# A change to a kernel

A Trainium2 kernel in raw Bass. Each change is traced through the code before it is run; then its result is given, and at the end why.

## The inputs

From the reference program:

~~~python
D_MODEL = 1024
BATCH = 1
SEQ = 1024
DEPTH = 2
N_META = 16
D_MIX = 1024
FOURIER_HEADS = 4
FOURIER_HEAD_DIM = 64
D_FOURIER = FOURIER_HEADS * FOURIER_HEAD_DIM
POOL_WINDOWS = (2, 4, 8, 16)
N_POOL_GROUPS = 4
POOL_GROUP_DIM = 64
D_POOL = N_POOL_GROUPS * POOL_GROUP_DIM
MLA_HEADS = 4
QK_NOPE_DIM = 128
QK_ROPE_DIM = 64
V_HEAD_DIM = 128
D_ATTN = MLA_HEADS * V_HEAD_DIM
Q_LORA_RANK = 384
KV_LORA_RANK = 256
ROPE_THETA = 10000.0
QUERY_BLOCK = 128
NORM_EPS = 1e-6
IN_SIZES = (D_FOURIER, D_FOURIER, D_POOL, D_POOL, Q_LORA_RANK, KV_LORA_RANK, QK_ROPE_DIM, D_ATTN)
D_IN = 2 * D_FOURIER + 2 * D_POOL + Q_LORA_RANK + KV_LORA_RANK + QK_ROPE_DIM + D_ATTN
DEPTH_2 = 1
PLE_DIM = 256
N_BRANCHES = 4
BRANCH_WIDTH = D_MODEL // 4
HEAD_DIM = 64
N_HEADS = BRANCH_WIDTH // HEAD_DIM
S5_GROUP_CH = 16
S5_GROUPS = BRANCH_WIDTH // S5_GROUP_CH
S5_STATE = 64
RWKV_DECAY_LORA = 64
RWKV_AAA_LORA = 64
RWKV_GATE_LORA = 128
D_FF = 4 * D_MODEL
QBLOCK = 128
LN_EPS = 1e-5
def setup_inputs(seed=0):
    out = dict(first_inputs(seed))
    for name, value in second_inputs(seed + 1).items():
        if name != "x":
            out[name + "_2"] = value
    return out
def setup_inputs(seed=0):
    import zlib
    import numpy as np
    out = dict(_drawn_inputs(seed))
    spreads = {}
    factors = {'q_norm_w': 3.501, 'kv_norm_w': 2.747}
    for name, (base, spread) in spreads.items():
        noise = np.random.default_rng([zlib.crc32(name.encode()), seed]).standard_normal(out[name].shape)
        drawn = base * np.exp(spread * noise) if base else spread * noise
        out[name] = __import__('jax').numpy.asarray(drawn.astype(out[name].dtype))
    for name, factor in factors.items():
        out[name] = (out[name] * factor).astype(out[name].dtype)
    return out
~~~

## The kernel

This version passes the check below. Parts that the changes do not touch are left out, as marked.

~~~python
from contextlib import ExitStack, contextmanager
from functools import partial
import math
import numpy as np
import concourse.bass as bass
from concourse import mybir
F32 = mybir.dt.float32
I32 = mybir.dt.int32
FR = mybir.dt.float32r
ACT = mybir.ActivationFunctionType
ALU = mybir.AluOpType
AX = mybir.AxisListType.X
# ... lines 13 to 38 left out
class Core:
# ... lines 40 to 56 left out
    def place(self, name, shape, at, dt=F32):
        base = -(-self.nc.sbuf_base // 32) * 32
        with self.scope():
            if at > base:
                self.tensors += 1
                self.ctx.enter_context(self.nc.sbuf_tensor(f"fill_{self.tensors}", [P, (at - base) // 4], F32))
            assert -(-self.nc.sbuf_base // 32) * 32 == at
# ... lines 64 to 113 left out
        self.core, self.tiles, self.taken = core, tiles, 0
# ... lines 115 to 214 left out
        self.core, self.g, self.acc, self.hi, self.lo, self.nch, self.ch = core, g, acc, hi, lo, nch, ch
# ... lines 216 to 242 left out
class ScaledProducts:
    AHEAD = 4
    def __init__(self, core, n, hi, lo, src, scale, nch, ch, r, r_cols, rows, sq, follows):
        self.core, self.n, self.hi, self.lo, self.src, self.scale = core, n, hi, lo, src, scale
# ... lines 247 to 287 left out
    def scalar_start(self, act, ready):
        for k in range(KT):
            ready(act, k)
            self.core.nc.scalar.activation(self.hi(k), self.src(k), ACT.Copy, scale=self.scale(k)).then_inc(self.x_hi, 1)
            if k in self.squares:
                n = self.squares.index(k)
# ... lines 294 to 300 left out
        self.core.nc.vector.scalar_tensor_tensor(out=self.lo(k), in0=self.src(k), scalar=self.scale(k),
                                                 in1=self.hi(k).bitcast(F32), op0=ALU.mult, op1=ALU.subtract) \
# ... lines 303 to 483 left out
class PairedProducts:
# ... lines 485 to 492 left out
        self.core, self.io, self.hi, self.lo, self.w = core, io, hi, lo, core.weights
# ... lines 494 to 501 left out
        self.slots, self.before, last = [], [], {}
# ... lines 503 to 565 left out
    def scalar_weight(self, act, x):
        p, j = divmod(x, 7)
        if j in (self.S1, self.S3, self.S2, self.S4):
            act.wait_ge(self.w_sums, 4 * p + (self.S1, self.S3, self.S2, self.S4).index(j) + 1)
# ... lines 570 to 586 left out
    def tensor_pair(self, pe, p):
        nc = self.core.nc
        for j in range(7):
# ... lines 590 to 599 left out
            for kk in range(KT // 2):
# ... lines 601 to 603 left out
                if p == 0 and j in (self.S1, self.S3, self.S2, self.A22):
                    pe.wait_ge(self.t_lo_done, 4 * kk + (self.S1, self.S3, self.S2, self.A22).index(j) + 1)
# ... lines 606 to 652 left out
        self.core.nc.vector.scalar_tensor_tensor(out=self.quarter(p, i), in0=self.quarter(p, i), scalar=scale, in1=self.r[:, cols],
                                                 op0=ALU.mult, op1=ALU.mult).then_inc(self.step, 1)
    def vector_first(self, dve, p):
        before = self.STEPS * p
# ... lines 657 to 666 left out
        before = self.STEPS * p
# ... lines 668 to 853 left out
        self.core, self.io, self.hi, self.lo, self.r, self.stage = core, io, hi, lo, r, stage
# ... lines 855 to 1096 left out
        self.core, self.dve, self.slots, self.row_step, self.counts_in = core, dve, slots, row_step, counts_in
# ... lines 1098 to 1427 left out
(M_IDENT, M_HEADS, M_BEFORE, M_UPTO, M_LOW0, M_NEG_AFTER, M_NEG_FROM, M_KEY_BEFORE, M_LEVEL) = range(9)
# ... lines 1429 to 1477 left out
        self.core, self.io, self.gates, self.ybr, self.y_hi, self.y_lo = core, io, gates, ybr, y_hi, y_lo
# ... lines 1479 to 1492 left out
        core, nc, w, io = self.core, self.core.nc, self.core.weights, self.io
# ... lines 1494 to 1597 left out
def attention_branches(core, io, gates, masks, vecs, ybr):
# ... lines 1599 to 1617 left out
    count = HEADS2 * NQ2
# ... lines 1619 to 1641 left out
    with core.phase("at_f_in", "at_f_out", "at_fb0", "at_fb1", "at_qk0", "at_qk1", "at_v_in", "at_s5_in", "at_ones",
# ... lines 1643 to 1695 left out
        def _(pool):
            nc.gpsimd.memset(one[:], 1.0).then_inc(ones_set, 1)
            pool.wait_ge(ones_set, 1)
            for n, mask in enumerate((M_IDENT, M_NEG_FROM, M_NEG_AFTER)):
                nc.gpsimd.tensor_copy(exact[:, n, :], masks[:, mask, :]).then_inc(exact_set, 1)
# ... lines 1701 to 1873 left out
def rwkv_branch(core, io, gates, masks, vecs, ybr):
# ... lines 1875 to 1892 left out
    with core.phase("zeroed", "rw_diff", "rw_mix", "rw_act", "rw_prod", "rw_saved", "lora_in", "rw_kk", "rw_sq",
                    "rw_sums", "rw_sqrt", "rw_wide", "rw_spread", "rw_normed", "rw_decay", "rw_ones", "rw_step",
                    *[f"rw_in{m}" for m in range(8)]) as \
            (block, zeroed, diff, mixed, acted, prod, saved, lora_in, kk_ready, sq_ready, sums_done, sqrt_ready,
# ... lines 1897 to 1961 left out
        def _(act):
# ... lines 1963 to 1969 left out
            for n in range(6):
# ... lines 1971 to 1980 left out
                ins.then_inc(saved, 1)
                if kind == 0:
                    act.wait_ge(saved, n + 1)
# ... lines 1984 to 1992 left out
        def _(pe):
            def head_sums():
                pe.wait_ge(sq_ready, 1)
                for j in range(2):
                    for t in range(8):
                        at = 16 * j + 2 * t
                        last = nc.tensor.matmul(core.psum[:, 4, at:at + 2], sq[:, j, t * P:(t + 1) * P],
# ... lines 2000 to 2012 left out
            for n in range(6):
                kind, j = n // 2, n % 2
                rows = (slice(0, 64), slice(64, P), slice(0, P))[kind]
                if n >= 2:
                    pe.wait_ge(saved, n - 1)
# ... lines 2018 to 2135 left out
def rwkv_chunks(core, gates, masks, raw, xs, mids, state, ybr, rows_kept):
    nc = core.nc
    psum = core.psum
    count = T2 // P
# ... lines 2140 to 2143 left out
    more = core.sb("gram_more", [P, 2, 4, P])
    low = ybr[:, 0:4, :].rearrange("p a t -> p (a t)").rearrange("p (l h n) -> p l h n", l=2 + LEVELS - 1, h=4)
    low_halves = ybr[:, 0:4, :].rearrange("p a t -> p (a t)").rearrange("p (l x h n) -> p l x h n", l=8, x=2, h=4)
    halves_of = [slice(0, 64), slice(64, P)]
    crossed = [(slice(0, 64), slice(64, P)), (slice(64, P), slice(0, 64))]
    gram = ybr[:, 6:8, :].rearrange("p a t -> p (a t)").rearrange("p (i h n) -> p i h n", i=4, h=4)
    inv = xs[:, 6:8, :].rearrange("p a t -> p (a t)").rearrange("p (b m) -> p b m", b=2)
    def AT(c):
        return low[:, c % 2]
    def level(n):
        return low_halves[:, 1 + n, 0]
    def inverses(c):
        return inv[:, c % 2, 0:512].rearrange("p (i h n) -> p i h n", i=2, h=4)
    def whole(c):
        return inv[:, c % 2, 512:1024].rearrange("p (h n) -> p h n", h=4)
    def saved(c, i):
        return 6 * c + (1, 3, 4, 5, 6)[i]
    def kept(c, i):
        return more[:, i - 1] if c % 2 and i else gram[:, 3 * (c % 2) + i]
    def here(c):
        return slice(c * P, c * P + P)
    def there(c):
        return slice(c * P + 4, c * P + 4 + P)
    def r(c):
        return xs[:, 0:2, here(c)]
    def k(c):
        return xs[:, 2:4, here(c)]
    def v(c):
        return xs[:, 4:6, here(c)]
    def x(c):
        return raw[:, 0:2, there(c)]
    def b(c):
        return raw[:, 2:4, there(c)]
    def half(h, at=0):
        return slice(at + h * CH2, at + (h + 1) * CH2)
    def half_mask(i, rows):
        return masks[rows, i, rows].unsqueeze(1).broadcast_to([64, 4, 64])
    def half_ident():
        return ident[:].unsqueeze(1).broadcast_to([P, 4, 64])
    def grams_of(i):
        return psum[:, 6:8, 256 * (i % 2):256 * (i % 2) + 256].rearrange("p e (j n) -> p e j n", j=2)
    def by_halves(four_heads):
        return four_heads.rearrange("p (j e) n -> p e j n", e=2)
    def two_by_two(i):
        return masks[:, i, :].unsqueeze(1).unsqueeze(1).broadcast_to([P, 2, 2, P])
    def pair_banks(g):
        return psum[:, 2 * g:2 * g + 2, P:2 * P].rearrange("p x (h n) -> p x h n", h=2)
    with core.phase("c_zeroed", "c_diff", "c_exp", "c_scaled", "c_padded", "c_T", "c_Tsaved", "c_gram", "c_gsaved",
                    "c_level", "c_first", "c_y", "c_ysaved", "c_xy", "c_inv", "c_rhs", "c_rsaved", "c_u", "c_usaved",
                    "c_out", "c_osaved", "c_state", "c_stepped", "c_chain", "c_ident", "c_whole") as \
            (block, zeroed, diff_ready, exp_done, scaled_ready, padded_ready, T_done, T_saved, gram_done, gram_saved,
             level_ready, first_ready, y_done, y_saved, xy_done, inv_ready, rhs_done, rhs_saved, u_done, u_saved,
             out_done, out_saved, state_done, state_ready, dve_step, ident_ready, whole_ready):
        @block.scalar
        def _(act):
            def exponentials(h, i):
                rel, ld = raw[:, 6:8, half(h, 4)], raw[:, 4:6, half(h, 4)]
                if i == 0:
                    nc.scalar.activation(ybr[:, 4:6, half(h)], rel, ACT.Exp, scale=-1.0).then_inc(exp_done, 1)
                if i == 1:
                    act.wait_ge(diff_ready, h + 1)
                    nc.scalar.activation(ld, ld, ACT.Exp).then_inc(exp_done, 1)
                if i == 2:
                    act.wait_ge(exp_done, 3 * h + 1)
                    nc.scalar.activation(rel, rel, ACT.Exp).then_inc(exp_done, 1)
            act.wait_ge(rows_kept, 64)
            for i in range(3):
                exponentials(0, i)
            for c in range(-1, count + 1):
                for n in range(1, LEVELS):
                    if 0 <= c < count:
                        for g in range(2):
                            act.wait_ge(y_done, 24 * c + 4 * n + 2 * g - 2)
                            rows = slice(0, P) if n < LEVELS - 1 else halves_of[0]
                            nc.scalar.activation(XY[rows, 2 * g:2 * g + 2, :].rearrange("p h n -> p (h n)"),
                                                 psum[rows, 2 * g, 0:P], ACT.Copy).then_inc(y_saved, 1)
                    if c >= 1 and n == 1:
                        act.wait_ge(rhs_done, 2 * c)
                        nc.scalar.activation(rhs[:, 0, :], psum[:, 4, 0:256], ACT.Copy).then_inc(rhs_saved, 1)
                    if c >= 1 and n == 2:
# ... lines 2224 to 2230 stand in the diff
                        nc.scalar.activation(ybr[:, BR_RWKV:BR_RWKV + 2, here(c - 1)],
                                             psum[:, 4, 0:256].rearrange("p (j n) -> p j n", j=2), ACT.Copy) \
                            .then_inc(out_saved, 1)
                    if c == 0 and n <= 3:
# ... lines 2235 to 2240 stand in the diff
                        act.wait_ge(T_done, 2 * c + 4)
                        nc.scalar.activation(tm[:, (c + 1) % 2, 2].rearrange("p j n -> p (j n)"), psum[:, 7, 0:256],
                                             ACT.Copy).then_inc(T_saved, 1)
        @block.vector
        def _(dve):
            link = chain(dve, dve_step)
            def scale(h, i):
                now, old = half(h), half(h, 4)
                ins = None
                if i == 0:
                    dve.wait_ge(exp_done, 3 * h + 1)
                    ins = nc.vector.tensor_tensor(raw[:, 2:4, old], raw[:, 2:4, old], ybr[:, 4:6, now], ALU.mult)
                if i == 1:
                    ins = nc.vector.tensor_tensor(xs[:, 2:4, now], xs[:, 2:4, now], ybr[:, 4:6, now], ALU.mult)
                if i == 2:
                    dve.wait_ge(exp_done, 3 * h + 2)
                    ins = nc.vector.tensor_tensor(raw[:, 0:2, old], raw[:, 0:2, old], raw[:, 4:6, old], ALU.mult)
                if i == 3:
                    dve.wait_ge(exp_done, 3 * h + 3)
                    ins = nc.vector.tensor_tensor(xs[:, 0:2, now], xs[:, 0:2, now], raw[:, 6:8, old], ALU.mult)
                ins.then_inc(scaled_ready, 1)
            for h in range(2):
                nc.vector.tensor_tensor(raw[:, 4:6, half(h, 4)], raw[:, 6:8, half(h, 4)], raw[:, 4:6, half(h, 4)],
                                        ALU.subtract).then_inc(diff_ready, 1)
            gates.vector(dve)
            for i in range(4):
                scale(0, i)
            gates.vector(dve)
            for c in range(-1, count + 1):
                f = c + 1
                X, XT = inverses(f)[:, 0], inverses(f)[:, 1]
                for n in range(1, LEVELS):
                    if 0 <= c < count:
                        for g in range(2):
                            dve.wait_ge(xy_done, 24 * c + 4 * n + 2 * g - 2)
                            if n < LEVELS - 1:
                                both = inverses(c)[:, :, 2 * g:2 * g + 2, :]
                                nc.vector.tensor_tensor(both, both, pair_banks(g), ALU.subtract).then_inc(inv_ready, 1)
                            else:
                                nc.vector.tensor_scalar(whole(c)[0:64, 2 * g:2 * g + 2, 64:P], pair_banks(g)[0:64, 1],
                                                        -1.0, None, ALU.mult).then_inc(inv_ready, 1)
# ... lines 2282 to 2288 stand in the diff
                        if f == 0:
                            for rows in halves_of:
# ... lines 2291 to 2296 stand in the diff
                                                    .broadcast_to([64, 2, 2, 64]), ALU.mult).then_inc(gram_saved, 1)
                        dve.wait_ge(gram_saved, saved(f, 1))
                        for rows, other in crossed:
                            link(nc.vector.tensor_tensor(XT[other], AT(f)[rows, :, rows], half_mask(M_LEVEL, rows),
                                                         ALU.mult))
                    if 1 <= c < count and n == 3:
                        dve.wait_ge(state_done, 2 * c)
                        grown = rhs[:, 2, 0:P].rearrange("p (j n) -> p j n", j=2)
                        for rows in halves_of:
                            link(nc.vector.tensor_tensor(grown[rows], state[rows, :, rows],
                                                         psum[rows, 5, 0:P].rearrange("p (j n) -> p j n", j=2),
                                                         ALU.add))
                        for rows in halves_of:
                            nc.vector.tensor_tensor(state[rows, :, rows], grown[rows],
                                                    mids[rows, 2, :, c - 1:c].broadcast_to([64, 2, 64]), ALU.mult) \
                                .then_inc(state_ready, 1)
                    if f < count and n == 3:
                        if f == 0:
# ... lines 2315 to 2321 stand in the diff
                                .then_inc(gram_saved, 1)
        @block.gpsimd
        def _(pool):
            def widen(c):
                pool.wait_ge(inv_ready, 12 * c + 10)
                for rows, other in crossed:
                    nc.gpsimd.tensor_copy(whole(c)[rows, :, rows], inverses(c)[other, 1]).then_inc(whole_ready, 1)
            pool.wait_ge(gates.core.weights.split_done, gates.g0 + gates.split_next + 1)
            pool.wait_ge(rows_kept, 64)
            for f in range(count):
                pool.wait_ge(gram_saved, saved(f, 0))
                for n in range(1, LEVELS - 1):
                    if f:
                        pool.wait_ge(y_done, 24 * (f - 1) + 4 * n)
                    for rows in halves_of:
                        nc.gpsimd.tensor_tensor(level(n)[rows], AT(f)[rows, :, rows], half_mask(M_LEVEL + n, rows),
                                                ALU.mult).then_inc(level_ready, 1)
                if f:
                    widen(f - 1)
            widen(count - 1)
            pool.wait_ge(whole_ready, 2 * count)
        @block.tensor
        def _(pe):
            def grams(c, i):
                one, two = ((b(c), x(c)), (x(c), b(c)), (k(c), x(c)), (b(c), r(c)), (k(c), r(c)))[i]
                for j in range(2):
                    for e, rows in enumerate(halves_of):
                        last = nc.tensor.matmul(psum[:, 6 + e, 256 * (i % 2) + j * P:256 * (i % 2) + j * P + P],
                                                one[rows, j, :], two[rows, j, :], start=True, stop=True)
                        if j == 1:
                            last.then_inc(gram_done, 1)
            def start(c, step):
                if step == 0:
                    pe.wait_ge(scaled_ready, 4 if c < count // 2 else 8)
# ... lines 2356 to 2363 stand in the diff
                                                   masks[:, M_IDENT, :])
                    last.then_inc(T_done, 1)
# ... lines 2366 to 2376 stand in the diff
                time_major, GT, RBT, RKT = tm[:, c % 2], kept(c, 0), kept(c, 1), kept(c, 2)
                if step == 0:
                    pe.wait_ge(gram_saved, saved(c, 2))
                    pe.wait_ge(T_saved, 2 * c + 2)
                    if c:
                        pe.wait_ge(state_ready, 2 * c)
                        pe.wait_ge(out_saved, c)
                    for j in range(2):
                        for rows in halves_of:
                            nc.tensor.matmul(psum[rows, 4, j * P:(j + 1) * P], x(c)[:, j, rows], state[:, j, :],
                                             start=True, stop=False)
                        for e in range(2):
                            hd = 2 * j + e
                            for rows in halves_of:
                                last = nc.tensor.matmul(psum[rows, 4, hd * 64:(hd + 1) * 64], GT[:, hd, rows],
                                                        time_major[:, 2, j, e * 64:(e + 1) * 64],
                                                        start=False, stop=(e == 1))
                                if hd == 3:
                                    last.then_inc(rhs_done, 1)
                if step == 1:
                    pe.wait_ge(rhs_saved, c + 1)
                    pe.wait_ge(inv_ready, 12 * c + 12)
                    pe.wait_ge(whole_ready, 2 * c + 2)
                    pe.wait_ge(zeroed, min(c, 1) + 1)
                    for hd in range(4):
                        cols = slice(hd * 64, (hd + 1) * 64)
                        for rows in halves_of:
                            last = nc.tensor.matmul(psum[rows, 5, cols], whole(c)[:, hd, rows], rhs[:, 0, cols],
                                                    start=True, stop=True)
                            if hd == 3:
                                last.then_inc(u_done, 1)
                if step == 2:
                    pe.wait_ge(u_saved, c + 1)
                    pe.wait_ge(gram_saved, saved(c, 4))
                    for j in range(2):
                        for rows in halves_of:
                            nc.tensor.matmul(psum[rows, 4, j * P:(j + 1) * P], state[:, j, rows], r(c)[:, j, :],
                                             start=True, stop=False)
                        for e, rows in enumerate(halves_of):
                            hd = 2 * j + e
                            nc.tensor.matmul(psum[rows, 4, j * P:(j + 1) * P], rhs[:, 1, hd * 64:(hd + 1) * 64],
                                             RBT[:, hd, :], start=False, stop=False)
                        for e, rows in enumerate(halves_of):
                            last = nc.tensor.matmul(psum[rows, 4, j * P:(j + 1) * P], time_major[:, 2, j, rows],
# ... lines 2421 to 2426 stand in the diff
                                hd = 2 * j + e
                                nc.tensor.matmul(psum[rows, 5, j * 64:(j + 1) * 64], time_major[:, 0, j, rows],
                                                 rhs[:, 1, hd * 64:(hd + 1) * 64], start=True, stop=False)
                            for e, rows in enumerate(halves_of):
                                last = nc.tensor.matmul(psum[rows, 5, j * 64:(j + 1) * 64], time_major[:, 1, j, rows],
                                                        time_major[:, 2, j, rows], start=False, stop=True)
                                if j == 1:
                                    last.then_inc(state_done, 1)
            for n in range(2):
                gates.wait_read(pe, gates.piece // KT - 2 + n)
            for c in range(-1, count + 1):
                X, XT = inverses(c)[:, 0], inverses(c)[:, 1]
                f = c + 1
                for n in range(1, LEVELS):
                    if 0 <= c < count:
                        if n < LEVELS - 1:
                            pe.wait_ge(level_ready, 10 * c + 2 * n)
                        for g in range(2):
                            if n == 1:
                                pe.wait_ge(first_ready, 2 * c + 2)
                            else:
                                pe.wait_ge(inv_ready, 12 * c + 2 * n + g - 3)
                            for hd in (2 * g, 2 * g + 1):
                                to = slice(64 * (hd % 2), 64 * (hd % 2) + 64)
                                if n == LEVELS - 1:
                                    last = nc.tensor.matmul(psum[0:64, 2 * g, to], AT(c)[0:64, hd, 64:P], X[0:64, hd, :],
                                                            start=True, stop=True)
                                    continue
                                for rows, other in crossed:
                                    last = nc.tensor.matmul(psum[other, 2 * g, to], level(n)[rows, hd, :], X[rows, hd, :],
                                                            start=True, stop=True)
                                    if hd % 2:
# ... lines 2459 to 2466 stand in the diff
                            if n == 1 and c:
                                pe.wait_ge(inv_ready, 12 * c + g - 1)
                            to = pair_banks(g)
                            for e in range(2):
                                hd = 2 * g + e
                                if n == LEVELS - 1:
                                    last = nc.tensor.matmul(to[0:64, 1, e, :], XY[0:64, hd, :], XT[0:64, hd, :],
                                                            start=True, stop=True)
                                    continue
                                for rows, other in crossed:
                                    nc.tensor.matmul(to[other, 0, e, :], XT[rows, hd, :], XY[rows, hd, :],
                                                     start=True, stop=True)
                                    last = nc.tensor.matmul(to[rows, 1, e, :], XY[rows, hd, :], XT[rows, hd, :],
                                                            start=True, stop=True)
                                    if e:
# ... lines 2482 to 2489 stand in the diff
        self.core, self.ident = core, ident
        self.at = self.FIN_AT
        self.yg = self.home("s5_rows", [P, S5_G, P])
        self.fin = h_all[:, 5:7, 0:T2].rearrange("p a (t n) -> p a t n", t=8)
        assert self.at == self.SMALL_AT
        self.pw = self.home("s5_powers", [P, 2, SC + 1, 8])
        self.aw = self.home("s5_shift_powers", [P, 3, 7, 8])
        self.bb = self.home("s5_bbar", [P, 3, 8, S5_CH])
        self.at = self.SHORT_AT
        self.par = self.home("s5_par", [P, 3, 8])
        self.bc = self.home("s5_bc", [P, 4, 8, S5_CH])
        self.tmp = self.home("s5_tmp", [P, 16, 8])
        self.rnd = self.home("s5_round", [P, 8], I32)
        self.products = self.home("s5_products", [P, 2, 4 * 8])
        self.at = self.LATE_AT
        self.u = self.home("s5_u", [P, 2, T2])
        self.ug = self.home("s5_ug", [P, S5_G, NCH])
        self.kt = self.home("s5_scan_tmp", [P, 2, 2, T2])
        self.hout = self.home("s5_out", [P, 2, S5_G, (SC + 1) * S5_CH])
        self.glu = self.home("s5_glu", [P, 2, 2, P])
        self.scratch = h_all[:, 3, 0:T2].rearrange("p (a n) -> p a n", a=2)
    def home(self, name, shape, dt=F32):
        at = self.at
        self.at += -(-4 * math.prod(shape[1:]) // 64) * 64
        return self.core.place(name, shape, at, dt)
    SEMAPHORES = ("s5_dve", "s5_exp", "s5_ang", "s5_sin", "s5_par_in", "s5_bc_in", "s5_u_in",
                  "s5_out_made", "s5_out_cleared")
    def begin(self, semaphores):
        (self.stepped, self.exp_ready, self.ang_ready, self.sin_ready, self.par_in, self.bc_in,
         self.u_in, self.out_made, self.out_cleared) = semaphores
    def sync_parameters(self, sp, io):
        sp.dma_start(self.par[:], io["s5_par"]).then_inc(self.par_in, 16)
        sp.dma_start(self.bc[:], io["s5_bc"]).then_inc(self.bc_in, 16)
    def load_rows(self, act, io):
        for m in range(2):
            act.dma_start(self.u[:, m, :], io["proj2"][P_S5 + m]).then_inc(self.u_in, 16)
            for i in range(SC):
                act.dma_start(self.ug[S5_CH * i:S5_CH * (i + 1), 8 * m:8 * m + 8, :],
                             io["proj2"][P_S5 + m].rearrange("(g c) (i n) -> i c g n", g=8, i=SC)[i]) \
                    .then_inc(self.u_in, 16)
    def wait_rows(self, eng):
        eng.wait_ge(self.u_in, 16 * 2 * (SC + 1))
    def scalar_clear(self, act):
        for e in range(2):
            rows = slice(64 * e, 64 * e + 64)
            for part in range(2):
                out = self.hout[rows, part].rearrange("p (t e) n -> p t e n", e=2)[:, :, 1 - e, :]
                self.core.nc.scalar.activation(out, self.ident[rows, 0:1].unsqueeze(2).broadcast_to(out.shape), ACT.Copy,
                                               scale=0.0).then_inc(self.out_cleared, 1)
    def scalar_step(self, act):
        act.wait_ge(self.par_in, 16)
        self.core.nc.scalar.activation(self.tmp[:, 0, :], self.par[:, 2, :], ACT.Exp).then_inc(self.exp_ready, 1)
    def scalar_angle(self, act):
        nc, tmp = self.core.nc, self.tmp
        act.wait_ge(self.ang_ready, 1)
        nc.scalar.activation(tmp[:, 1, :], tmp[:, 1, :], ACT.Exp).then_inc(self.exp_ready, 1)
        nc.scalar.activation(tmp[:, 4, :], tmp[:, 2, :], ACT.Sin).then_inc(self.sin_ready, 1)
        nc.scalar.activation(tmp[:, 5, :], tmp[:, 2, :], ACT.Sin, scale=0.5).then_inc(self.sin_ready, 1)
    def vector(self, dve):
        nc = self.core.nc
        self.link = link = chain(dve, self.stepped)
        def tt(o, a, b_, op):
            link(nc.vector.tensor_tensor(o, a, b_, op))
        def ts(o, a, s1, s2, op0, op1=ALU.bypass):
            link(nc.vector.tensor_scalar(o, a, s1, s2, op0, op1) if s2 is not None
                 else nc.vector.tensor_scalar(o, a, s1, None, op0))
        self.tt, self.ts = tt, ts
    def cmul(self, out_re, out_im, ar, ai, br, bi, p, q):
        tt = self.tt
        tt(p, ar, br, ALU.mult)
        tt(q, ai, bi, ALU.mult)
        tt(p, p, q, ALU.subtract)
        tt(q, ar, bi, ALU.mult)
        tt(out_im, ai, br, ALU.mult)
        tt(out_im, out_im, q, ALU.add)
        return p
    def vector_angle(self, dve):
        nc, tt, ts, link, rnd = self.core.nc, self.tt, self.ts, self.link, self.rnd
        lre, lim = self.par[:, 0, :], self.par[:, 1, :]
        dt, mag, ang, turns, t1 = (self.tmp[:, i, :] for i in (0, 1, 2, 3, 10))
# ... lines 2570 to 2881 left out
def output_and_mlp(core, io, gates, ybr, r, vecs, ones, ident):
# ... lines 2883 to 2900 left out
    kept = [[core.place("w_kept", [P, KT, P], at + n * row, FR) for at in kept_at] for n in range(2)]
# ... lines 2902 to 3139 left out
        self.core, self.half, self.tiles, self.sm, self.bank = core, half, tiles, small, bank
# ... lines 3141 to 3240 left out
        self.core.nc.scalar.activation(self.x(k), self.x(k), ACT.Identity, bias=self.b(k), scale=self.g(k)) \
# ... lines 3242 to 3247 left out
class BlockMlp:
# ... lines 3249 to 3257 left out
    def __init__(self, core, io, x, x_hi, x_lo, hidden, total, r, values, firsts, norms, semaphores):
        self.core, self.io, self.x, self.x_hi, self.x_lo, self.hidden = core, io, x, x_hi, x_lo, hidden
# ... lines 3260 to 3285 left out
        self.act_ops, self.dve_ops, self.banks, self.before, latest = [0], [0], [], [], {4: None, 0: None, 2: None}
        for e, (half, kind, q, d, end) in enumerate(self.doubles):
# ... lines 3288 to 3303 left out
        self.last = self.chunks.index((1, 1, 0, 0, 0))
        self.last_double = self.doubles.index((1, 1, 0, 0, self.last + 3))
    def where(self, j):
        return self.chunks[j]
    def double(self, j):
        return next(e for end, e in sorted(self.ended.items()) if end >= j)
    def operand(self, j):
        half, second, q, pair, group = self.where(j)
        place = self.ORDERS[second].index(q)
# ... lines 3313 to 3378 left out
        return self.slot(self.core.weights.sums, j) if self.where(j)[2] in self.SUMS else self.raw[j % 3][:, 0:4]
# ... lines 3380 to 3500 left out
    def total_part(self, e, below, c):
        half, kind, q, d, end = self.doubles[e]
# ... lines 3503 to 3510 left out
        self.core.nc.scalar.activation(self.first_part(e, below, c), self.bank_pair(e), ACT.Copy, scale=scale) \
# ... lines 3512 to 3529 left out
    def value(self, pe, m):
        e = self.doubles.index((0, 2, None, m, None))
# ... lines 3532 to 3537 left out
    def make(self, block):
        nc, core, w = self.core.nc, self.core, self.core.weights
        before, after = self.firsts
# ... lines 3541 to 3605 left out
        def _(pe):
            for j in range(self.n):
# ... lines 3608 to 3612 left out
                if j == self.chunks.index((0, 1, 0, 0, 0)):
# ... lines 3614 to 3637 left out
        def _(act):
# ... lines 3639 to 3642 left out
            def squared(e, below, c):
                half, kind, q, d, end = self.doubles[e]
# ... lines 3645 to 3655 left out
            for j in range(self.n):
                e = self.ended.get(j - 2)
                half, kind, q, d, end = self.doubles[e or 0]
# ... lines 3659 to 3666 left out
                half, kind, q, d, end = self.doubles[e or 0]
# ... lines 3668 to 3750 left out
        def _(dve):
# ... lines 3752 to 3775 left out
            def gate_values(m):
                part = self.total[:, m, :]
                e = self.doubles.index((0, 2, None, m, None))
# ... lines 3779 to 3781 left out
            def gated_sum(m):
                part = self.total[:, m, :]
                e = self.doubles.index((0, 2, None, m, None))
# ... lines 3785 to 3795 left out
            for j in range(self.n):
# ... lines 3797 to 3799 left out
                half, kind, q, d, end = self.doubles[e or 0]
# ... lines 3801 to 3827 left out
                half, kind, q, d, end = self.doubles[e or 0]
# ... lines 3829 to 3837 left out
                if j == self.chunks.index((0, 1, 0, 0, 0)):
# ... lines 3839 to 3928 left out
def second_tables():
# ... lines 3930 to 3934 left out
    m[:, M_BEFORE] = r < c
    m[:, M_UPTO] = r <= c
# ... lines 3937 to 3977 left out
        core = Core(nc, ctx)
# ... lines 3979 to 3988 left out
        core.weights = Weights(core, tiles)
# ... lines 3990 to 4015 left out
~~~

## The check

Each version is built for the chip and then run in the instruction-level simulator with its race detector on. The run must end, and the outputs must be finite and agree with the reference within bounds. A version can fail by a data race, a semaphore race, a deadlock, NaN or inf, wrong values, a read of memory that it has not written, or a refusal by the build. The simulator fills memory that was never written with NaN and refuses most reads of bytes that still belong to an earlier tile. The race detector takes semaphore waits and drains, with what follows from them, as order. Queue order serves between TensorE's matmuls and transposes, except in the row-tile case below; on another engine it does not order a compute instruction's write after an earlier compute instruction's read, whatever the distance. It also counts as data races, when nothing orders them, two engines on one PSUM bank and 32-partition quadrant, reads included; two matmuls from different row tiles of one tiling mode into one bank and quadrant; and two Pool instructions in which different Q7 cores both read or both write the same 16 partitions, the cores being counted from each operand's start partition. A wait on an engine's compute instruction covers its earlier compute instructions. Most reads of SBUF or PSUM bytes last written under another tensor's name are refused, padding included.

## Change 1, to the kernel above

~~~diff
--- before.py
+++ after.py
@@ -2224,7 +2224,7 @@
                         act.wait_ge(u_done, 2 * c)
                         nc.scalar.activation(rhs[:, 1, :], psum[:, 5, 0:256], ACT.Copy, scale=-1.0) \
                             .then_inc(u_saved, 1)
-                    if c >= 1 and n == 3:
+                    if c >= 1 and n == 4:
                         act.wait_ge(out_done, 2 * c)
                         if c == 1:
                             act.wait_ge(scaled_ready, 8)
@@ -2235,6 +2235,8 @@
                         exponentials(1, n - 1)
                     if c + 1 < count and n == 3:
                         act.wait_ge(T_done, 2 * c + 3)
+                        if c >= 1:
+                            act.wait_ge(state_done, 2 * c)
                         nc.scalar.activation(tm[:, (c + 1) % 2, 0:2].rearrange("p a j n -> p (a j n)"), psum[:, 6, :],
                                              ACT.Copy).then_inc(T_saved, 1)
                     if c + 1 < count and n == 4:
@@ -2282,7 +2284,7 @@
                     if c == 0 and n <= 4:
                         scale(1, n - 1)
                     if f < count and n == 1:
-                        dve.wait_ge(gram_done, 10 * f + 4)
+                        dve.wait_ge(gram_done, 10 * f + 2)
                         nc.vector.tensor_tensor(by_halves(AT(f)), grams_of(0), two_by_two(M_BEFORE), ALU.mult) \
                             .then_inc(gram_saved, 1)
                     if f < count and n == 2:
@@ -2291,6 +2293,7 @@
                                 nc.vector.tensor_copy(ident[rows], masks[rows, M_IDENT, rows]).then_inc(ident_ready, 1)
                         if f < 2:
                             nc.vector.memset(whole(f)[64:P, :, 0:64], 0.0).then_inc(zeroed, 1)
+                        dve.wait_ge(gram_done, 10 * f + 4)
                         for rows in halves_of:
                             nc.vector.tensor_tensor(by_halves(X)[rows], grams_of(1)[rows, :, :, rows],
                                                     masks[rows, M_LOW0, rows].unsqueeze(1).unsqueeze(1)
@@ -2315,7 +2318,7 @@
                             dve.wait_ge(ident_ready, 2)
                         nc.vector.tensor_tensor(X, half_ident(), X, ALU.subtract).then_inc(first_ready, 1)
                         nc.vector.tensor_tensor(XT, half_ident(), XT, ALU.subtract).then_inc(first_ready, 1)
-                    for i, at, mask in ((2, 4, M_BEFORE), (3, 5, M_UPTO), (4, 6, M_UPTO)):
+                    for i, at, mask in ((2, 5, M_BEFORE), (3, 5, M_UPTO), (4, 6, M_UPTO)):
                         if f < count and n == at:
                             dve.wait_ge(gram_done, 10 * f + (8, 8, 10)[i - 2])
                             nc.vector.tensor_tensor(by_halves(kept(f, i - 2)), grams_of(i), two_by_two(mask), ALU.mult) \
@@ -2356,8 +2359,10 @@
                     if c:
                         pe.wait_ge(gram_saved, saved(c - 1, 4))
                     grams(c, 0)
+                if step == 1:
+                    pe.wait_ge(gram_saved, saved(c, 0))
                     grams(c, 1)
-                if step == 1:
+                if step == 2:
                     pe.wait_ge(gram_saved, saved(c, 1))
                     for n in range(4):
                         last = nc.tensor.transpose(psum[:, 6, n * P:(n + 1) * P], (b(c), k(c))[n // 2][:, n % 2, :],
@@ -2366,11 +2371,12 @@
                     for j in range(2):
                         last = nc.tensor.transpose(psum[:, 7, j * P:(j + 1) * P], v(c)[:, j, :], masks[:, M_IDENT, :])
                     last.then_inc(T_done, 1)
-                if step == 2:
+                if step == 3:
                     pe.wait_ge(T_saved, 2 * c + 2)
                     grams(c, 2)
+                if step == 4:
                     grams(c, 3)
-                if step == 3:
+                if step == 5:
                     pe.wait_ge(gram_saved, saved(c, 3))
                     grams(c, 4)
             def end(c, step):
@@ -2421,6 +2427,8 @@
                                                     RKT[:, 2 * j + e, :], start=False, stop=True)
                             if j == 1:
                                 last.then_inc(out_done, 1)
+                if step == 3:
+                    pe.wait_ge(u_saved, c + 1)
                     if c + 1 < count:
                         for j in range(2):
                             for e, rows in enumerate(halves_of):
@@ -2459,8 +2467,10 @@
                                         last.then_inc(y_done, 1)
                             if n == LEVELS - 1:
                                 last.then_inc(y_done, 2)
-                    if c >= 1 and n <= 3:
-                        end(c - 1, n - 1)
+                    if c >= 1 and n <= 4:
+                        end(c - 1, (0, 1, 3, 2)[n - 1])
+                    if f < count and n == 5:
+                        start(f, 3)
                     if 0 <= c < count:
                         for g in range(2):
                             pe.wait_ge(y_saved, 12 * c + 2 * n + g - 1)
@@ -2482,8 +2492,8 @@
                                         last.then_inc(xy_done, 1)
                             if n == LEVELS - 1:
                                 last.then_inc(xy_done, 2)
-                    if f < count and n in (1, 3, 4, 6):
-                        start(f, (1, 3, 4, 6).index(n))
+                    if f < count and n != 4:
+                        start(f, (0, 1, 2, 3, 4, 5)[n - 1])
 class S5Inputs:
     FIN_AT, SMALL_AT, LATE_AT, SHORT_AT = 44032, 52224, 57344, 192512
     def __init__(self, core, ident, h_all):
~~~

### Trace

1. The diff, hunk by hunk.
 - ScalarE: the copy of bank 4 into `ybr` moves from n == 3 to n == 4.
 - ScalarE: for c >= 1 a wait `state_done >= 2c` is added before the copy into `tm[:, (c+1)%2, 0:2]`.
 - VectorE: the first gram at n == 1 waits for `gram_done` 10f+2 instead of 10f+4; the second, at n == 2, gets its own wait on 10f+4.
 - VectorE: the mask step for gram 2 moves from n == 4 to n == 5.
 - TensorE: `start` is split into six steps; step 1 waits on `gram_saved` saved(c,0).
 - TensorE: `end` step 2 is split; the state matmuls into bank 5 become step 3, with `u_saved >= c+1`.
 - TensorE: the call order is `end(c-1, (0, 1, 3, 2)[n - 1])` for n <= 4; `start(f, 3)` goes before the XY matmuls of n = 5, and the others follow at n != 4.

2. Constants. `y_done` counts 24 per chunk: two per g, two g, so n = 1..6 and LEVELS = 7. `level_ready` at 10 per chunk covers n = 1..5, which agrees. `inv_ready` gets 12. `saved(c, i)` is 6c + (1, 3, 4, 5, 6)[i]; the two halves of gram 1 give the jump from 1 to 3.

3. Does the new start order lock up at f = 0? PE at n = 1 issues grams(0,0), `gram_done` 2. DVE waits for 2 and gives `gram_saved` 1. PE at n = 2 waits for 1 and issues grams(0,1), `gram_done` 4; DVE gives `gram_saved` 3. PE at n = 3 waits for 3, transposes into banks 6 and 7, `T_done` 1 and 2. ScalarE copies at n = 3 and n = 4, `T_saved` 2. PE at n = 5 waits for 2, issues grams 2, then grams 3: `gram_done` 8. DVE at n = 5 waits for 8 twice and gives 4, then 5. PE at n = 6 waits for 5, grams 4, `gram_done` 10. No cycle appears.

4. Middle trip, c = 3, f = 4. `start(4, 3)` precedes XY of n = 5, waiting for `T_saved` 10. ScalarE gives that at its n = 4, after its wait `out_done >= 6`. PE gives out_done 6 in `end(2, 2)` at n = 4, before XY of n = 4; ScalarE saves Y of n = 4 before waiting. The added wait `state_done >= 6` at ScalarE n = 3 is met by `end(2, 3)` at PE n = 3, before the transposes. DVE at n = 5 waits for xy_done of n = 5, then `gram_done` 48, given after that XY. This closes.

5. Last trip, c = count: `end(count-1, 3)` only waits on `u_saved >= count`, since c + 1 < count is false; `end(count-1, 2)` gives `out_done` 2·count at n = 4, and ScalarE at n = 4 waits for exactly that. No hang.

6. Banks 6 and 7: can PE write while DVE reads? grams(f,1) waits for saved(f,0), so the read of gram 0 is done. grams(f,2) and grams(f,3) have no `gram_saved` wait between them, but DVE reads neither until 10f+8. grams(f,4) waits for saved(f,3). Transposes wait for saved(f,1), and grams 2 for both copies. The bank pairs remain apart.

7. Is `tm` overwritten early? Chunk c-1 and f = c+1 share a slot. Its parts 0 and 1 are read last by `end(c-1, 3)`, covered by the new `state_done >= 2c`. Part 2 is also read by `end(c-1, 2)`; ScalarE writes part 2 at n = 4 after its `out_done >= 2c`. Both close.

8. Are `kept` slots safe? `RBT` and `RKT` of c-1 are read by `end(c-1, 2)` at n = 4; DVE writes kept(f, 0..2) of the same parity at n = 5 or 6 behind `gram_done` 10f+8, given by later matmuls. TensorE completes matmuls in program order, per the Trainium skill's TensorE page, so this closes. Bank 5: the state matmuls wait for `u_saved`; the next user, `end(c, 1)`, comes after `state_ready >= 2c` in `end(c, 0)`.

9. Who still reads `state` when it is updated? `end` step 2 reads the old state: `nc.tensor.matmul(psum[rows, 4, j * P:(j + 1) * P], state[:, j, rows], r(c)[:, j, :], ...)`. DVE at n = 3 does `dve.wait_ge(state_done, 2 * c)`, forms `grown` and writes `state[rows, :, rows]`. Formerly `state_done` came from matmuls issued after the output matmuls in the same step, so the wait covered the reads.

10. Now at c = 1: PE n = 3 runs `end(0, 3)`, `state_done` reaches 2. DVE may then write `state`. The reads for chunk 0 come in `end(0, 2)` at PE n = 4, later than the increment. Does any other wait put the write after those reads? In that DVE branch the only other waits are the links of its own chain. `out_done` and `out_saved` are not waited on there.

11. Does any PE wait order the reads after the write instead? Between them PE waits, for Y of n = 4, on `inv_ready` 12+5 and 12+6, which DVE gives at the top of its n = 3 body, before the state update. `level_ready` comes from Pool, whose waits are on `gram_saved` and `y_done`. `end(0, 2)` waits on `u_saved` 1 and `gram_saved` 6, both older. `state_ready` is first awaited by `end(1, 0)` at c = 2. So no order exists either way: PE reads `state` in SBUF while DVE may write it. If the write lands first, chunk 0's output uses chunk 1's state, so values would be wrong as well.

12. Other moved reads: `rhs[:, 1]` is rewritten by ScalarE only after `u_done` 2(c+1), later on PE. The bank 4 copy at n = 4 precedes `end(c, 0)` through `out_saved >= c`. The rest closes.

13. Forecast: the waits are satisfiable, and the bank and `tm` moves close. The unordered `state` write against the output matmuls of chunk c-1 is present for every 1 <= c < count, starting at c = 1. The race detector should report it before any comparison of values.

Verdict before the run: it fails with a data race (chance of passing: 4 in 100).

### Result

The version failed with a data race.

~~~text
RaceCondition: Single-core race (core 0)
WRITE(state_131) without proper synchronization with prior op READ(state_131) which is PE instruction #9016, but this WRITE is only synchronized with PE instructions through #9001.
Prior Instruction I-16354 :  PE Matmult wait:S[c_gsaved_16]>=6 out=[dt.float32@psum_set+2048:[[4096, 64], [1, 128]]] in=[dt.float32@rw_mixed_129_set:[[8192, 128], [1, 128]], dt.float32@state_131_set:[[256, 128], [1, 64]]] start_tensor_calc=True stop_tensor_calc=False tile_size=(128, 64) tile_position=(0, 0) 
Current Instruction I-15525 : DVE TensorTensor wait:S[c_chain_16]>=8 out=[dt.float32@state_131_set:[[256, 64], [128, 2], [1, 64]]] in=[dt.float32@rhs_134_set+512:[[768, 64], [1, 128]], dt.float32@mids_130_set+32:[[48, 64], [8, 2], [0, 64]]] op=AluOpType.mult  update:S[c_stepped_16]++1
~~~

## Trying a fix

Steps 9 to 11 found this. The READ(state_131), PE #9016, is the bank-4 output matmul waiting c_gsaved_16>=6 in end(0, 2). The DVE WRITE follows PE only through #9001, from state_done. The state update must also wait for out_done 2c; that keeps the new order.

~~~diff
--- before.py
+++ after.py
@@ -2305,4 +2305,5 @@
                     if 1 <= c < count and n == 3:
                         dve.wait_ge(state_done, 2 * c)
+                        dve.wait_ge(out_done, 2 * c)
                         grown = rhs[:, 2, 0:P].rearrange("p (j n) -> p j n", j=2)
                         for rows in halves_of:
~~~

out_done reaches 2c on the last output matmuls of chunk c-1, after every old read of state. The risk is a deadlock, because DVE at n == 3 now awaits PE at n == 4. Before those matmuls PE needs only inv_ready 12c+6, level_ready, u_saved c and gram_saved 6c, all independent of the state update. The state_ready waits come a trip later. A hidden second race remains possible but looks unlikely. Chance of passing: 91 in 100.

The patched version passed the check.

The run confirms that waiting for `out_done` 2c removes the race and closes no cycle; it was not run on a chip. The patch is a cure and gives up the overlap of the state update with the output matmuls. The forecast's "needs only" is false: `start(f, 2)` at n = 3 also waits for `gram_saved` 6c+9, and XY of n = 3 for `y_saved` up to 12c+6. Both come earlier. The forecast's "from state_done" is false too. DVE waits at the top of its n = 3 body for `xy_done` 24c+12, which PE gives in XY of n = 3, after the state matmuls of `end(c-1, 3)`. Counting back from #9016 over the eight Y matmuls of n = 4 and the six transposes gives #9001 as the last XY matmul of n = 3. That wait does not cover the output matmuls either, since they come at n = 4.

## Why change 1 failed

The rule comes from the code and the Trainium skill's overview: engines synchronise only through semaphores. An increment on a TensorE matmul covers the matmuls before it, not those after it. In the original kernel the output matmuls preceded the state matmuls, so `state_done` covered their reads of `state`. A chip could be harmed too: chunk 0's output could use the updated state. That was not run.

The trace in hindsight. Steps 9 to 11 decided it, and their conclusion holds, as do their recounted values: `state_done` 2, `inv_ready` 17 and 18, `gram_saved` 6, `u_saved` 1. Step 11 is false where it says that Pool's waits are on `gram_saved` and `y_done`: Pool also waits on `rows_kept` and `split_done` at its start, and on `inv_ready` 12c+10 in `widen(c)`. None of these that precede `level_ready` 10c+8 depends on the state update of trip c: the latest `widen` before it is that of chunk c-2. The failing run reported chunk 0's output read against the write at c = 1; it showed nothing of the later chunks. The patched version passed with one wait for every 1 <= c < count, which fits step 13's view that this was the one unordered pair. The wrong values named in step 11 were not observed.

To carry over. When two groups of matmuls on one queue are swapped, check which earlier reads the second group's completion increment used to cover, and whether the engine that waits on it overwrites their operand.
